# A change to a kernel

A Trainium2 kernel in Tile. Each change is traced through the code before it is run; then its result is given, and at the end why.

## The inputs

From the reference program:

~~~python
D_MODEL = 1024
BATCH = 1
SEQ = 512
DEPTH = 2
BLOCK_Q = 128
EPS = 1e-6
NEG_INF = -1e30
ROPE_THETA = 10000.0
MLA_HEADS = 8
MLA_Q_RANK = 256
MLA_KV_RANK = 128
MLA_NOPE = 64
MLA_ROPE = 32
MLA_QK = MLA_NOPE + MLA_ROPE
MLA_V = 64
SB_HEADS = 8
SB_DIM = 64
SB_WIDTH = SB_HEADS * SB_DIM
FOX_HEADS = 16
FOX_DIM = 64
FOX_WIDTH = FOX_HEADS * FOX_DIM
D_FF = ((8 * D_MODEL // 3 + 255) // 256) * 256
EVEN_IN = MLA_Q_RANK + MLA_KV_RANK + MLA_ROPE + 3 * SB_WIDTH
EVEN_OUT = MLA_HEADS * MLA_V + SB_WIDTH
ODD_IN = 3 * FOX_WIDTH + FOX_HEADS
ODD_OUT = FOX_WIDTH
DEPTH_2 = 1
N_MEM = 256
MLSTM_HEADS = 4
MLSTM_HEAD_DIM = D_MODEL // MLSTM_HEADS
MLSTM_DIM = MLSTM_HEADS * MLSTM_HEAD_DIM
MLSTM_CHUNK = 128
CONV_WIDTH = 4
SGU_GROUPS = 8
SGU_GROUP_DIM = D_MODEL // SGU_GROUPS
SGU_DIM = SGU_GROUPS * SGU_GROUP_DIM
SGU_CHUNK = 128
N_BRANCH = 2
IN_WIDTHS = (2 * MLSTM_DIM, MLSTM_DIM, MLSTM_DIM, MLSTM_HEADS, MLSTM_HEADS, SGU_DIM, SGU_DIM, N_BRANCH * D_MODEL)
def setup_inputs(seed=0):
    out = dict(first_inputs(seed))
    for name, value in second_inputs(seed + 1).items():
        if name != "x":
            out[name + "_2"] = value
    return out
def setup_inputs(seed=0):
    import zlib
    import numpy as np
    out = dict(_drawn_inputs(seed))
    spreads = {}
    factors = {'l0_mla_q_a_norm': 3.482,
     'l0_mla_q_norm': 2.677,
     'l0_mla_k_norm': 2.927,
     'norm_mix_g_2': 4.083,
     'b_gate_2': 8.0,
     'conv_b_2': 35.214,
     'mh_norm_g_2': 8.0,
     'sgu_norm_g_2': 5.923,
     'b_s_2': 5.2,
     'norm_x_g_2': 8.0,
     'norm_mem_g_2': 8.0,
     'norm_moe_g_2': 3.078,
     'b_rg_2': 29.988,
     'b_re_2': 19.912,
     'norm_f_g_2': 7.947}
    for name, (base, spread) in spreads.items():
        noise = np.random.default_rng([zlib.crc32(name.encode()), seed]).standard_normal(out[name].shape)
        drawn = base * np.exp(spread * noise) if base else spread * noise
        out[name] = __import__('jax').numpy.asarray(drawn.astype(out[name].dtype))
    for name, factor in factors.items():
        out[name] = (out[name] * factor).astype(out[name].dtype)
    return out
~~~

## The kernel

This version passes the check below. Parts that the changes do not touch are left out, as marked.

~~~python
from contextlib import ExitStack
import concourse.bass as bass
import concourse.tile as tile
from concourse import mybir
F32 = mybir.dt.float32
F32R = mybir.dt.float32r
BF = mybir.dt.bfloat16
I32 = mybir.dt.int32
U32 = mybir.dt.uint32
AF = mybir.ActivationFunctionType
ALU = mybir.AluOpType
AX = mybir.AxisListType
PSUM = bass.MemoryType.PSUM
D = 1024
# ... lines 15 to 28 left out
class K:
    def __init__(self, ctx, tc, a, o):
# ... lines 31 to 33 left out
        self.const = e(tc.tile_pool(name="const", bufs=1))
        self.rp = e(tc.tile_pool(name="rp", bufs=1))
        self.wstack = e(ExitStack())
        self.tmp = self.wstack.enter_context(tc.tile_pool(name="tmp", bufs=2))
        self.act = self.wstack.enter_context(tc.tile_pool(name="act", bufs=1))
        self.wp = self.wstack.enter_context(tc.tile_pool(name="wp", bufs=1))
        self.ps = e(tc.tile_pool(name="ps", bufs=4, space=PSUM))
        self.pt = e(tc.tile_pool(name="pt", bufs=2, space=PSUM))
        self.pa = e(tc.tile_pool(name="pa", bufs=2, space=PSUM))
# ... lines 43 to 47 left out
        nc.vector.tensor_scalar(self.ident[:], i[:], 0.0, None, op0=ALU.is_equal)
        self.identb = c.tile([128, 128], BF, name="identb")
        nc.vector.tensor_scalar(self.identb[:], i[:], 0.0, None, op0=ALU.is_equal)
        self.mask_q = c.tile([128, 128], BF, name="mask_q")
        nc.vector.tensor_scalar(self.mask_q[:], i[:], 0.0, -1e30, op0=ALU.is_gt, op1=ALU.mult)
        self.x = c.tile([128, 4, D], F32, name="x")
    def mark(self, name):
        pass
# ... lines 56 to 59 left out
    def mm(self):
        return self.ps.tile([128, 512], F32, name="mm", tag="mm")
    def tr(self):
        return self.pt.tile([128, 512], F32, name="tr", tag="tr")
    def wload(self, src, nk, C, raws=None):
        pieces = self.wpieces(src, nk, C, raws)
        p = next(pieces)
# ... lines 67 to 70 left out
    def wraw(self, src, k0, nk, C, eng=None):
        n = min(max(1, 2048 // C), nk - k0)
        raw = self.rp.tile([128, 2048], F32, name="raw", tag="raw", bufs=2)
        (eng or self.nc.sync).dma_start(raw[:, : n * C].rearrange("p (k c) -> p k c", c=C), src[:, k0:k0 + n, :])
        return raw
    def wpieces(self, src, nk, C, raws=None):
# ... lines 77 to 79 left out
        for k0 in range(0, nk, kb):
            n = min(kb, nk - k0)
            raw = raws.pop(0) if raws else self.wraw(src, k0, nk, C)
            for s0 in range(0, n, max(1, kb // 2)):
                m = min(max(1, kb // 2), n - s0)
                hi = self.wp.tile([128, 1024], F32R, name="whi", tag="whi", bufs=4)
                lo = self.wp.tile([128, 1024], F32R, name="wlo", tag="wlo", bufs=4)
                rr = raw[:, s0 * C:(s0 + m) * C]
                nc.scalar.copy(hi[:, : m * C], rr)
                nc.vector.tensor_tensor(out=lo[:, : m * C], in0=rr, in1=hi[:, : m * C].bitcast(F32), op=ALU.subtract)
                h3 = hi[:, : m * C].rearrange("p (k c) -> p k c", c=C)
                l3 = lo[:, : m * C].rearrange("p (k c) -> p k c", c=C)
                for kk in range(m):
                    out.append((k0 + s0 + kk, h3[:, kk], l3[:, kk]))
# ... lines 94 to 98 left out
        mt(ps, ahi, bhi, start=start, stop=False)
        mt(ps, ahi, blo, start=False, stop=False)
        mt(ps, alo, bhi, start=False, stop=stop)
    def ws(self, *args, **kw):
        for _ in self.ws_steps(*args, **kw):
            pass
    def ws_steps(self, src, nk, C, hT, evac, N=512):
        nj = C // 128
        ps = [None] * nj
        for piece in self.wload(src, nk, C):
            for j in range(nj):
                if piece[0][0] == 0:
                    ps[j] = self.mm()
                for k, hi, lo in piece:
                    bh, bl = hT(k)
                    self.mm3(ps[j][:, :N], hi[:, j * 128:(j + 1) * 128], lo[:, j * 128:(j + 1) * 128], bh, bl, k == 0, k == nk - 1)
                if piece[-1][0] == nk - 1:
                    evac(j, ps[j])
                yield
    def narrow(self, src, hT, evac):
        nc = self.nc
        raw = self.rp.tile([128, 2048], F32, name="raw", tag="raw", bufs=2)[:, :256].rearrange("p (k c) -> p k c", c=32)
        both = self.wp.tile([128, 1024], F32R, name="whi", tag="whi", bufs=4)[:, :512].rearrange("p (k c) -> p k c", c=64)
        nc.sync.dma_start(raw, src)
        nc.scalar.copy(both[:, :, :32], raw)
        nc.vector.tensor_tensor(out=both[:, :, 32:], in0=raw, in1=both[:, :, :32].bitcast(F32), op=ALU.subtract)
        ps = self.mm()
        for k in range(8):
            for n in range(2):
                nc.tensor.matmul(ps[:64, :], both[:, k, :], hT(k)[n], start=k + n == 0, stop=k + n == 8)
        part = self.tmp.tile([128, D], F32, name="xn", tag="xn")[:64, :512]
        nc.scalar.copy(part, ps[:64, :])
        sel = self.tmp.tile([64, 36], F32, name="sel_n", tag="sel_n", bufs=1)
        nc.vector.tensor_reduce(out=sel[:, :32], in_=self.ident[:64, :64].rearrange("p (j f) -> p f j", f=32), op=ALU.add, axis=AX.X)
        nc.vector.tensor_copy(sel[:, 32:], sel[:, 4:8])
        ps = self.mm()
        nc.tensor.matmul(ps[:36, :], sel[:], part, start=True, stop=True)
        evac(0, ps)
    def ts(self, *args, **kw):
        for _ in self.ts_steps(*args, **kw):
            pass
    def ts_steps(self, src, nk, C, hT, evac, nt=4, first=False, last=False, whole=False, fine=False, bank=None, raws=None):
        ps = [None] * nt
        n = -(-nk // 2)
# ... lines 143 to 149 left out
        pieces = self.wload(src, nk, C, raws)
        for size in sizes:
            group = [kk for _ in range(size) for kk in next(pieces)]
            for t in range(nt):
                if group[0][0] == 0:
                    ps[t] = (bank or self.mm)()
                for k, hi, lo in group:
                    ah, al = hT(k)
                    sl = slice(t * 128, (t + 1) * 128)
                    self.mm3(ps[t][:, :C], ah[:, sl], al[:, sl], hi, lo, k == 0, k == nk - 1)
                    if (whole or fine) and k % 2 and k != group[-1][0]:
                        yield
                if group[-1][0] == nk - 1:
                    evac(t, ps[t])
                yield
    def rstd(self, out, ss, n, act=False):
        nc = self.nc
        w = ss.shape[-1]
        P = ss.shape[0]
        v = self.tmp.tile([128, 8], F32, name="rs_v", tag="rs_v")[:P, :w]
        r = self.tmp.tile([128, 8], F32, name="rs_r", tag="rs_r")[:P, :w]
        q = self.tmp.tile([128, 8], F32, name="rs_q", tag="rs_q")[:P, :w]
        tt = nc.vector.tensor_tensor
        nc.vector.tensor_scalar(v, ss, 1.0 / n, EPS, op0=ALU.mult, op1=ALU.add)
# ... lines 174 to 184 left out
            nc.vector.tensor_scalar(q, q, -0.5, 1.5, op0=ALU.mult, op1=ALU.add)
            tt(out=out if act or i == 2 else r, in0=r, in1=q, op=ALU.mult)
    def bcast(self, src, n, name, pool=None, tag=None, eng=None, bufs=1):
        t = (pool or self.tmp).tile([128, n], F32, name=name, tag=tag or name, bufs=bufs)
        (eng or self.nc.gpsimd).dma_start(t[:], bass.AP(tensor=src.tensor, offset=src.offset, ap=[[0, 128], [1, n]]))
        return t
    def norm_tile(self, src, gb, n=D, act=True):
        nc = self.nc
        xn = self.tmp.tile([128, D], F32, name="xn", tag="xn")[:, :n]
        ss = self.tmp.tile([128, 1], F32, name="ss", tag="ss", bufs=4)
        nc.scalar.activation(xn, src, AF.Square, accum_out=ss[:])
        rs = self.tmp.tile([128, 1], F32, name="rs", tag="rs", bufs=4)
        self.rstd(rs[:], ss[:], n, act)
        nc.vector.scalar_tensor_tensor(xn, src, rs[:], gb, op0=ALU.mult, op1=ALU.mult)
        return xn
    def split_out(self, ps, hi, lo):
        self.nc.scalar.copy(hi, ps)
        self.nc.vector.tensor_tensor(out=lo, in0=ps, in1=hi.bitcast(F32), op=ALU.subtract)
    def to_T(self, src, nk, hi, lo, t):
        nc = self.nc
        for k0 in range(0, nk, 4):
            m = min(4, nk - k0)
            pt = self.tr()
            for k in range(m):
# ... lines 209 to 220 stand in the diff
        with self.tc.high_priority(offset=500):
            for t in range(4):
                xn[t] = self.norm_tile(self.x[:, t, :], gb[:])
                if not pinned:
                    self.to_T(xn[t], 8, hi, lo, t)
                elif t > 0:
                    self.to_T(xn[t - 1], 8, hi, lo, t - 1)
            if pinned:
                self.to_T(xn[3], 8, hi, lo, 3)
        self.nc = nc
        return lambda k: (hi[:, k], lo[:, k])
    def ffn(self, g, wgu, wdn):
        nc = self.nc
        gb = self.bcast(g, D, "gb")
        with self.tc.tile_pool(name="ff", bufs=1) as fp:
            def pair():
                return (fp.tile([128, 512], F32R, name="fhi", tag="fhi", bufs=13),
                        fp.tile([128, 512], F32R, name="flo", tag="flo", bufs=13))
            w0 = []
            for k0 in (0, 4):
                raw = self.rp.tile([128, 2048], F32, name="raw", tag="raw", bufs=2)
                nc.sync.dma_start(raw[:].rearrange("p (k c) -> p k c", c=512), wgu[0][:, k0:k0 + 4, :])
                for k in range(4):
# ... lines 244 to 250 stand in the diff
                    pg = {}
                    def evac(j, ps):
                        if j < 2:
                            sg = fp.tile([128, 512], F32, name="sg", tag="sg", bufs=3)
                            nc.scalar.activation(sg[:], ps[:], AF.Silu)
                            pg[j] = sg
                            return
                        sg = pg[j - 2]
                        hi, lo = pair()
                        nc.vector.tensor_tensor(out=sg[:], in0=sg[:], in1=ps[:], op=ALU.mult)
                        nc.scalar.copy(hi[:], sg[:])
                        nc.vector.tensor_tensor(out=lo[:], in0=sg[:], in1=hi[:].bitcast(F32), op=ALU.subtract)
                        hs.append((hi, lo))
                    if b == 0:
                        ps = [self.mm() for _ in range(4)]
                        for t in range(2):
                            sl = slice(t * 256, (t + 1) * 256)
                            for j in range(4):
                                js = slice(j * 128, (j + 1) * 128)
                                for k in range(8):
                                    bh, bl = hT(k)
                                    self.mm3(ps[j][:, sl], w0[k][0][:, js], w0[k][1][:, js], bh[:, sl], bl[:, sl], k == 0, k == 7)
                                if t == 1:
                                    evac(j, ps[j])
                    else:
                        self.ws(wgu[b], 8, 512, hT, evac)
                nk = 2 * (b1 - b0)
                for half in range(2):
# ... lines 279 to 281 left out
                    self.ts(wdn[half][:, 2 * b0:2 * b1, :], nk, 512, lambda k: (hs[k][0][:], hs[k][1][:]), evac2, last=b0 > 0 and half == 1)
    def copy(self, i, out, src, scale=None):
        if i % 2:
            if scale is None:
                self.nc.vector.tensor_copy(out, src)
            else:
                self.nc.vector.tensor_scalar(out, src, scale, None, op0=ALU.mult)
        else:
            if scale is None:
                self.nc.scalar.copy(out, src)
            else:
                self.nc.scalar.mul(out, src, scale)
    def attn_steps(self, pool, pairs):
        nc = self.nc
        po = {}
        def logits(s):
# ... lines 298 to 301 left out
            for h in range(2):
# ... lines 303 to 309 left out
                nc.scalar.activation(p[:, :n], ps[:, :n], AF.Exp, bias=nm[:], accum_out=l[:])
# ... lines 311 to 314 left out
        def turn(s, ps):
            i = s % 4
            out = []
            for h, p in enumerate(ps):
# ... lines 319 to 323 left out
                self.copy(i + h, pT[:, :n], pt[:, :n])
                out.append(pT)
            return out
        def values(s, pTs):
            v, ohi, olo = pairs[s // 4][3:]
            i = s % 4
            if i == 0:
                po[s // 4] = self.mm()
# ... lines 332 to 347 left out
    def sb_head(self, pool, q, k, v, po):
        nc = self.nc
        sps = {}
        for kb in (3, 2, 1, 0):
            n = 512 - kb * 128
            z = self.mm()
# ... lines 354 to 373 left out
            else:
                xn = self.tmp.tile([128, 2, 512], F32R, name="xn", tag="xn")
                sph, spl = xn[:, 0], xn[:, 1]
                nc.vector.tensor_copy(sph[:, :n], sp[:, :n])
                nc.vector.tensor_tensor(out=spl[:, :n], in0=sp[:, :n], in1=sph[:, :n].bitcast(F32), op=ALU.subtract)
# ... lines 379 to 412 left out
    def rope(self, pool, x, t, H):
        nc = self.nc
        g = nc.gpsimd
        c = self.cos[:, t:t + 1, :].to_broadcast([128, H, 16])
        s = self.sin[:, t:t + 1, :].to_broadcast([128, H, 16])
        r1, r2 = x[:, :, 64:80], x[:, :, 80:96]
        m = [pool.tile([128, H, 16], F32, name=f"rp{i}", tag=f"rp{i}", bufs=2) for i in range(4)]
# ... lines 420 to 423 left out
        g.tensor_tensor(out=r1, in0=m[0][:], in1=m[1][:], op=ALU.subtract)
        g.tensor_tensor(out=r2, in0=m[2][:], in1=m[3][:], op=ALU.add)
    def heads_T(self, src, H, w, dst, t, scale=None):
        nc = self.nc
        for h0 in range(0, H, 4):
# ... lines 429 to 432 left out
            self.copy(t, dst[:w, h0:h0 + m, t * 128:(t + 1) * 128], pt[:w, : m * 128].rearrange("p (h c) -> p h c", c=128), scale)
# ... lines 434 to 436 left out
    def even_(self):
        nc, a, tc = self.nc, self.a, self.tc
        ex = tc.tile_pool
# ... lines 440 to 445 left out
        for t in range(4):
            sync.dma_start(self.x[:, t, :], x3[:, t, :])
            if t == 0:
                gb = self.bcast(a["l0_attn_norm"], D, "gb", eng=sync)
# ... lines 450 to 452 left out
        hT = self.norm_T(gb, True)
# ... lines 454 to 465 left out
        with ex(name="e_act", bufs=1) as ea:
# ... lines 467 to 472 left out
            with ex(name="e_pre", bufs=1) as ep:
# ... lines 474 to 503 left out
                for g in range(2):
                    def ev_uq(t, ps):
                        x = ep.tile([128, 4, 96], F32, name="qtm", tag="qtm", bufs=4)
                        sc = ep.tile([128, 4, 96], F32, name="qsc", tag="qsc", bufs=2)
                        ss = ep.tile([128, 4], F32, name="ss4", tag="ss4", bufs=2)
# ... lines 509 to 518 left out
                    def ev_kv(t, ps):
                        x = ep.tile([128, 4, 96], F32, name="ktm", tag="qtm", bufs=4)
                        sc = ep.tile([128, 4, 96], F32, name="ksc", tag="qsc", bufs=2)
                        ss = ep.tile([128, 4], F32, name="ss4", tag="ss4", bufs=2)
# ... lines 523 to 552 left out
            with ex(name="e_at", bufs=1) as ep:
# ... lines 554 to 558 left out
                steps = self.attn_steps(ep, pairs)
                fill = rest
                for pr in range(4):
# ... lines 562 to 575 left out
                    for h in range(2):
                        hh = 2 * pr + h
# ... lines 578 to 586 left out
    def odd(self):
        nc, a, tc = self.nc, self.a, self.tc
        self.table("natural_log_exp_and_others")
        hT = self.norm_T(self.bcast(a["l1_attn_norm"], D, "gb"))
        with tc.tile_pool(name="o_act", bufs=1) as oa:
# ... lines 592 to 611 left out
            with tc.tile_pool(name="o_f", bufs=1) as of:
# ... lines 613 to 636 left out
            with tc.tile_pool(name="o_at", bufs=1) as ep:
                qk = {}
                def proj(b):
                    for n in "qk":
                        qk[n, b] = ep.tile([128, 4, 512], F32, name="f" + n, tag="f" + n, bufs=2)
                    def ev(t, ps):
                        x = tm[t % 2]
                        ss = ep.tile([128, 8], F32, name="ss8", tag="ss8", bufs=2)
# ... lines 645 to 649 left out
                        hs = slice(b * 4, b * 4 + 4)
# ... lines 651 to 683 left out
    def mixer(self):
        nc, a, tc = self.nc, self.a, self.tc
        g = nc.gpsimd
        tt = nc.vector.tensor_tensor
        stt = nc.vector.scalar_tensor_tensor
        self.table("natural_log_exp_and_others")
        hT = self.norm_T(self.bcast(a["m_norm_mix"], D, "gb"))
        with tc.tile_pool(name="m_act", bufs=1) as ma:
# ... lines 692 to 695 left out
            C = ma.tile([128, 4, 2, 257], F32, name="C", tag="C")
# ... lines 697 to 699 left out
            cb = ma.tile([128, 16], F32, name="cb")
# ... lines 701 to 711 left out
            with tc.tile_pool(name="m_if", bufs=1) as mi:
# ... lines 713 to 724 left out
                sel = mi.tile([4, 4], F32, name="sel")
# ... lines 726 to 773 left out
            with mw as mp:
                def conv(dst, blk):
                    def ev(j, ps):
                        T = blk * 4 + j
# ... lines 778 to 791 left out
                for c in range(4):
                    num = mp.tile([128, 4, 257], F32, name="num", tag="num", bufs=1)
                    ss = mp.tile([128, 4], F32, name="mss", tag="mss", bufs=2)
                    for h in range(4):
# ... lines 796 to 798 left out
                        E = mp.tile([128, 128], F32, name="E", tag="E", bufs=3)
# ... lines 800 to 829 left out
                    r = mp.tile([128, 4], F32, name="mr", tag="mr", bufs=2)
# ... lines 831 to 850 left out
                for blk in range(2):
# ... lines 852 to 854 left out
                    self.ts(a["m_w_sv"][blk], 8, 512, hT, ev_sv)
                self.mark("m.sgu")
                sgg = self.bcast(a["m_sgu_norm"], D, "gb")
                for t in range(4):
                    xs = vb[:, t, :]
                    sc = self.tmp.tile([128, D], F32, name="xn", tag="xn")
                    s1 = mp.tile([128, 1], F32, name="sgs", tag="sgs", bufs=2)
                    s2 = mp.tile([128, 1], F32, name="sgr", tag="sgr", bufs=2)
                    nc.scalar.activation(sc[:], xs, AF.Square, scale=0.5, accum_out=s1[:])
                    self.rstd(s2[:], s1[:], D)
                    nc.vector.tensor_scalar(s2[:], s2[:], 0.5, None, op0=ALU.mult)
                    stt(xs, xs, s2[:], sgg[:], op0=ALU.mult, op1=ALU.mult)
# ... lines 867 to 873 left out
                g.tensor_tensor(out=wsT[:], in0=wsT[:], in1=mk[:, None, :].to_broadcast([128, 8, 128]), op=ALU.mult)
# ... lines 875 to 879 left out
                self.mark("m.u")
                for blk in range(2):
# ... lines 882 to 887 left out
                    self.ts(a["m_w_u"][blk], 8, 512, hT, ev_u)
                def gate(w, dst, bias, after=None):
                    for blk in range(2):
                        if bias is not None:
                            gb = self.bcast(bias[blk * 512:(blk + 1) * 512], 512, *(("gb2", mp) if blk else ("gb",)))
                        def ev(t, ps):
# ... lines 894 to 896 left out
                            else:
                                tt(out=th[:], in0=ps[:], in1=gb[:], op=ALU.add)
                                nc.scalar.activation(th[:], th[:], AF.Tanh, scale=0.5)
                            d = dst(t)[:, blk * 512:(blk + 1) * 512]
                            stt(d, th[:], 1.0, d, op0=ALU.add, op1=ALU.mult)
                            if after:
                                after(blk, t)
                        self.ts(w[blk], 8, 512, hT, ev, last=after is not None)
                ya = lambda t: qT[:, t].rearrange("p a b -> p (a b)")
                self.mark("m.gates")
# ... lines 907 to 909 left out
                for blk, old in enumerate(("kT", "va")):
                    yT[blk] = ma.tile([128, 2, 4, 512], F32R, name=f"yT{blk}", tag=old)
# ... lines 912 to 916 left out
            self.cross_mem(ma.tile([128, 2, D], F32, name="mem", tag="C"))
            self.out_proj(a["m_w_out"], *[[yT[k // 4][:, i, k % 4] for k in range(8)] for i in range(2)])
    def cross_mem(self, mem):
# ... lines 920 to 922 left out
        xm = self.xstack.enter_context(self.tc.tile_pool(name="x_mem", bufs=1, side="right"))
# ... lines 924 to 926 left out
        gm = self.bcast(a["x_norm_mem"], D, "gb2", xm)
# ... lines 928 to 930 left out
    def cross(self, n1, n2, n3):
        nc, a, tc = self.nc, self.a, self.tc
        tt = nc.vector.tensor_tensor
        with tc.tile_pool(name="x_act", bufs=1) as xa:
            kT = xa.tile([128, 8, 256], F32, name="xkT")
            v = xa.tile([128, 2, D], F32, name="xv")
            qT = xa.tile([128, 8, 512], F32, name="xqT")
            mT = self.mT
            for b in range(2):
                self.ws(a["x_w_k"][b], 8, 512, mT, lambda j, ps: self.copy(j, kT[:, 4 * b + j, :], ps[:, :256]), N=256)
            for b in range(2):
                self.ts(a["x_w_v"][b], 8, 512, mT, lambda t, ps: self.copy(t, v[:, t, b * 512:(b + 1) * 512], ps[:]), nt=2)
            self.xstack.close()
            self.pieces, self.rings, self.next_piece = [], [], 0
            self.order = [(p, r) for p in range(16) for r in range(12)]
            self.total = n1 + n2 + n3
            self.n3 = n3 - 2
            self.ring(n1, "ring1", side="right")
            self.mark("x.q")
            hT = self.norm_T(self.bcast(a["x_norm_x"], D, "gb"))
            for b in range(2):
                self.ws(a["x_w_q"][b], 8, 512, hT, lambda j, ps: self.copy(j, qT[:, 4 * b + j, :], ps[:]))
            ohi, olo = self.new_T()
            self.mark("x.attn")
            def logits(s):
# ... lines 956 to 962 left out
                p = xa.tile([128, 256], F32, name="xp", tag="xp", bufs=5)
                l = xa.tile([128, 1], F32, name="xl", tag="xl", bufs=4)
                nc.scalar.activation(p[:], ps[:, :256], AF.Exp, bias=nm[:], scale=0.0625, accum_out=l[:])
# ... lines 966 to 968 left out
            def values(s, p):
                h, i = s // 4, s % 4
                if i == 0:
                    po[h] = [self.mm(), self.mm()]
# ... lines 973 to 975 left out
                pT = xa.tile([128, 256], F32, name="xpT", tag="xp", bufs=5)
                self.copy(i, pT[:], pt[:, :256])
# ... lines 978 to 989 left out
        self.ring(n2, "ring2", side="right")
        self.x_out = a["x_w_o"], [ohi[:, k] for k in range(8)], [olo[:, k] for k in range(8)]
    def piece(self):
# ... lines 993 to 1001 left out
        t = pool.tile([128, 2048], F32, name="raw", tag=tag, bufs=n)[:].rearrange("p (a b) -> p a b", a=2)
# ... lines 1003 to 1020 left out
    def ring(self, n, name, pool=None, **kw):
        self.rings.append((n, pool or self.ctx.enter_context(self.tc.tile_pool(name=name, bufs=1, **kw)), name if pool else "ring"))
        for i in range(n):
            self.piece()
    def moe(self, out):
        nc, a, tc = self.nc, self.a, self.tc
        g = nc.gpsimd
        tt = nc.vector.tensor_tensor
        stt = nc.vector.scalar_tensor_tensor
# ... lines 1030 to 1032 left out
        T, E = 64, 32
        ma = e(tc.tile_pool(name="moe_a", bufs=1, side="right"))
        code = ma.tile([128, 4, E], F32, name="code")
# ... lines 1036 to 1042 left out
        gc = ma.tile([128, 8], F32, name="gc")
        io = ma.tile([128, 128], F32, name="io")
        rowi = ma.tile([128, 1], F32, name="rowi")
        g.iota(rowi[:], pattern=[[0, 1]], base=0, channel_multiplier=1, allow_small_or_imprecise_dtypes=True)
        slot = ma.tile([128, 4, E], F32, name="slot")
        ones = ma.tile([128, 128], F32, name="ones")
        g.memset(ones[:], 1.0)
        fc = ma.tile([128, 8], F32, name="f_gain_c")
        nc.gpsimd.dma_start(fc[:], a["norm_f_c"])
        g.iota(io[:], pattern=[[1, 128]], base=1, channel_multiplier=0, allow_small_or_imprecise_dtypes=True)
        nc.gpsimd.dma_start(gc[:], a["e_norm_c"])
        pe = Pinned(nc.tensor, tc)
        def gather(sel, early=()):
            xe = []
            def rows(ps, k0, ts_, flat=False):
                for k in range(2):
                    ks = slice((k0 + k) * 128, (k0 + k + 1) * 128)
                    for t in ts_:
                        for i in range(2):
                            pe.matmul(ps[:, k * 256:(k + 1) * 256], hs[t][i][:, ks], sel(t), start=t + i == 0 and not (flat and k), stop=t + i == 4, skip_group_check=flat)
            first = [self.at() for _ in early[:2]]
            for ts_ in early:
                for k0, ps in zip((0, 2), first):
                    rows(ps, k0, ts_, True)
                yield xe
# ... lines 1068 to 1074 stand in the diff
                xe.append(xp.tile([128, 2, 256], F32, name="xe", tag="xe", bufs=4))
                for k in range(2):
                    o, col = ps[:, k * 256:(k + 1) * 256], gc[:, k0 + k:k0 + k + 1]
                    if k0 % 4:
                        ts(xe[-1][:, k, :], o, col, None, op0=ALU.mult)
                    else:
                        nc.scalar.mul(xe[-1][:, k, :], o, col)
                yield xe
        with tc.tile_pool(name="moe_r", bufs=1, side="right") as mr:
            def T_(shape, name, dt=F32):
                return mr.tile(shape, dt, name=name)
            bias = self.bcast(a["e_b"], 36, "e_bias", mr)
            wr = T_([128, 8, 36], "wr")
            nc.gpsimd.dma_start(wr[:], a["e_w_r"])
            pair, part = T_([128, 36], "pair"), T_([128, 128], "part")
            tt(out=pair[:], in0=self.ident[:, :36], in1=self.ident[:, T:T + 36], op=ALU.add)
            g.memset(part[:], 0.0)
            L = T_([128, 4, 36], "L")
            rs = T_([128, 4], "rs")
            sb = T_([128, 128], "strict_b", BF)
            ob = T_([128, 128], "ones_b", BF)
            nc.vector.tensor_scalar(sb[:], self.jp[:], 0.0, None, op0=ALU.is_gt)
            g.memset(ob[:], 1.0)
            desc = T_([128, E], "desc")
            ts(desc[:], io[:, :E], -1.0, E + 1.0, op0=ALU.mult, op1=ALU.add)
            tt(out=wr[:], in0=wr[:], in1=gc[:, :, None].to_broadcast([128, 8, 36]), op=ALU.mult)
            self.tmp = mr
            sel = ma.tile([128, 4, 2, 128], F32R, name="sel", tag="sel", bufs=1)
            def route(t):
                xt = self.x[:, t, :]
                ss = mr.tile([128, 1], F32, name="ss", tag="ss", bufs=4)
                hT = mr.tile([128, 8, 128], F32, name="rhT", tag="rhT", bufs=2)
                for k0 in (0, 4):
                    pt = self.tr()
                    for k in range(4):
                        nc.tensor.transpose(pt[:, k * 128:(k + 1) * 128], xt[:, (k0 + k) * 128:(k0 + k + 1) * 128], self.ident[:])
                    self.copy(k0 // 4 if t < 2 else 0, hT[:, k0:k0 + 4, :], pt[:].rearrange("p (k c) -> p k c", c=128))
                nc.scalar.activation(sel[:].rearrange("p t a s -> p (t a s)"), xt, AF.Square, accum_out=ss[:])
                self.rstd(rs[:, t:t + 1], ss[:], D, True)
                yield
                ps = self.at()
                for k in range(8):
                    nc.tensor.matmul(ps[k % 2 * T:k % 2 * T + 36, :128], wr[:, k, :], hT[:, k, :], start=k < 2, stop=k > 5)
                for i, p in enumerate((slice(0, 36), slice(T, T + 36))):
                    self.copy(i, part[p, :], ps[p, :128])
                yield
                nc.tensor.matmul(ps[:, 128:164], part[:], pair[:], start=True, stop=True)
                stt(L[:, t, :], ps[:, 128:164], rs[:, t:t + 1], bias[:], op0=ALU.mult, op1=ALU.add)
            self.mark("out_proj")
            for _ in self.out_steps(*self.x_out, 0, 0, 8):
                pass
            ways = [route(t) for t in range(4)]
# ... lines 1127 to 1151 stand in the diff
                red(out=m[:, r], in_=v, op=ALU.max, axis=AX.X)
                for t in range(r.start, r.stop):
                    stt(q[:, t], v[:, t - r.start], m[:, t:t + 1], desc[:, :n], op0=ALU.is_equal, op1=ALU.mult)
                red(out=j[:, r], in_=q[:, r], op=ALU.max, axis=AX.X)
                tt(out=q[:, r], in0=desc[:, None, :n].to_broadcast([128, r.stop - r.start, n]), in1=bc(j[:, r], n), op=ALU.is_equal)
            gm, v1, v2, jx = (T_([128, 4], n) for n in ("gm", "v1", "v2", "jx"))
            og, pen = (T_([128, 4, 4], n) for n in ("og", "pen"))
            em, o1, o2, cnt = (T_([128, 4, E], n) for n in ("em", "o1", "o2", "cnt"))
            cb = T_([128, 4, E], "cnt_b", BF)
            def choose(r):
                first_max(L[:, r, 0:4], 4, r, gm, og, jx)
                ts(pen[:, r], og[:, r], 2e30, -1e30, op0=ALU.mult, op1=ALU.add)
                for t in range(r.start, r.stop):
                    tt(out=em[:, t].rearrange("p (g j) -> p g j", j=8), in0=L[:, t, 4:36].rearrange("p (g j) -> p g j", j=8), in1=pen[:, t, :, None].to_broadcast([128, 4, 8]), op=ALU.min)
                first_max(em[:, r], E, r, v1, o1, jx)
                stt(em[:, r], o1[:, r], -2e30, em[:, r], op0=ALU.mult, op1=ALU.add)
# ... lines 1168 to 1184 stand in the diff
            nc.scalar.activation(ex[:], ex[:], AF.Exp)
            red(out=pg[:], in_=ex[:], op=ALU.add, axis=AX.X)
            nc.vector.reciprocal(pg[:], pg[:])
            tt(out=e2[:], in0=v2[:], in1=v1[:], op=ALU.subtract)
            nc.scalar.activation(e2[:], e2[:], AF.Exp)
            ts(dn[:], e2[:], 1.0, None, op0=ALU.add)
            nc.vector.reciprocal(dn[:], dn[:])
            tt(out=dn[:], in0=dn[:], in1=pg[:], op=ALU.mult)
            tt(out=e2[:], in0=e2[:], in1=dn[:], op=ALU.mult)
            tt(out=dn[:], in0=dn[:], in1=rs[:], op=ALU.mult)
            tt(out=e2[:], in0=e2[:], in1=rs[:], op=ALU.mult)
            tt(out=o1[:], in0=o1[:], in1=bc(dn, E), op=ALU.mult)
            tt(out=o2[:], in0=o2[:], in1=bc(e2, E), op=ALU.mult)
            tt(out=gate[:, :, :, 0:2], in0=o1[:].rearrange("p t (a b) -> p t a b", b=2), in1=o2[:].rearrange("p t (a b) -> p t a b", b=2), op=ALU.add)
            nc.vector.tensor_copy(gate[:, :, :, 2], bc(rs, E // 2))
            pc = self.at()
            for u in range(4):
                nc.tensor.matmul(pc[:, :E], ob[:], cb[:, u, :], start=u == 0, stop=u == 3)
            nc.vector.tensor_copy(tot[:], pc[:, :E])
        self.table("silu_and_others")
        mp = e(tc.tile_pool(name="moe_w", bufs=1, side="right", reuse_waits="tile"))
        self.mp, self.xp = mp, xp
        def hidden(pg, pu, gs, r, n=1):
            sg = mp.tile([128, 512], F32, name="sg", tag="sgm", bufs=1)
            nc.scalar.activation(sg[:], pg[:], AF.Silu, scale=r)
            for c in range(n):
                sl = slice(c * 512 // n, (c + 1) * 512 // n)
                stt(sg[:, sl], sg[:, sl], gs, pu[:, sl], op0=ALU.mult, op1=ALU.mult)
            return sg
        def turn(sg, n=1):
            hT = mp.tile([128, 4, 128], F32, name="hT", tag="hT", bufs=1)
            flat = hT[:].rearrange("p f s -> p (f s)")
            for c in range(n):
                pt = self.mm()
                sl = slice(c * 512 // n, (c + 1) * 512 // n)
                for f in range(sl.start, sl.stop, 128):
                    pe.transpose(pt[:, f:f + 128], sg[:, f:f + 128], self.ident[:])
                nc.scalar.copy(flat[:, sl], pt[:, sl])
            return hT
        def scatter(sel, cols, n):
            pt = self.tr()
            for t in range(4):
                pe.transpose(pt[:, t * 128:(t + 1) * 128], sel(t).bitcast(F32), self.ident[:])
            sT = mp.tile([128, 512], F32R, name="sT", tag="sT", bufs=2)
            nc.scalar.copy(sT[:], pt[:])
            pc = self.tr()
            for t in range(4):
                pe.matmul(pc[:, :n], sel(t).bitcast(F32), cols(t), start=t == 0, stop=t == 3)
# ... lines 1233 to 1235 left out
        def split_y(i, py):
            y = [mp.tile([128, 512], F32R, name=f"y{n}{i}", tag=f"y{n}" if i == 0 else t, bufs=1) for n, t in (("h", "hT"), ("l", "sgm"))]
            self.split_out(py[:], y[0][:], y[1][:])
            return slice(i * 512, (i + 1) * 512), y[0][:], y[1][:]
        def quarters(y):
            sl, yh, yl = y
            return [(slice(sl.start + c, sl.start + c + 256), yh[:, c:c + 256], yl[:, c:c + 256]) for c in (0, 256)]
# ... lines 1243 to 1253 left out
        def block_rows(j):
# ... lines 1255 to 1259 left out
            o3 = oh[:, None, :E].to_broadcast([128, 4, E])
            tt(out=pr_[:], in0=code[:], in1=o3, op=ALU.mult)
            red(out=cj[:], in_=pr_[:], op=ALU.add, axis=AX.X)
            ts(cj[:], cj[:], oh[:, E:E + 1], None, op0=ALU.subtract)
# ... lines 1264 to 1267 left out
            sel = ma.tile([128, 4, 128], F32R, name="sel_j", tag="sel", bufs=1)
            tt(out=sel[:], in0=cj[:, :, None].to_broadcast([128, 4, 128]), in1=io[:, None, :].to_broadcast([128, 4, 128]), op=ALU.is_equal)
            xe = []
            for i in range(2):
                xs = mp.tile([128, 512], F32, name="xs_j", tag=("yh", "yl")[i], bufs=1)
                ps = self.at()
                sl = slice(i * 512, (i + 1) * 512)
                for t in range(4):
                    pe.matmul(ps[:], sel[:, t, :], hs[t][0][:, sl], start=t == 0, stop=False)
                    pe.matmul(ps[:], sel[:, t, :], hs[t][1][:, sl], start=False, stop=t == 3)
                self.copy(i, xs[:], ps[:])
# ... lines 1279 to 1281 left out
                k4 = slice(4 * i, 4 * i + 4)
                xe.append(xp.tile([128, 4, 128], F32, name="xe_j", tag="xe", bufs=4))
                tt(out=xe[i][:], in0=pt[:].rearrange("p (k s) -> p k s", s=128), in1=gc[:, k4, None].to_broadcast([128, 4, 128]), op=ALU.mult)
            return (xe,) + scatter(lambda t: sel[:, t, :], lambda t: gj[:, t, :], 2)
        def block(rows, weights):
            xe, sT, gs = rows
            pg, pu = self.mm(), self.mm()
            for k in range(0, 8, 2):
                w = weights(k // 2)
                for kk in range(2):
                    for o, c in ((pg, 0), (pu, 512)):
                        pe.matmul(o[:], xe[k // 4][:, k % 4 + kk, :], w[:, kk, c:c + 512], start=k + kk == 0, stop=k + kk == 7)
            sg = hidden(pg, pu, gs[:, 0:1], gs[:, 1:2])
            hT = turn(sg)
            ys = []
            for i in range(2):
                py = self.mm()
                w = weights(4 + i)[:].rearrange("p a (b c) -> p (a b) c", c=512)
                for f in range(4):
                    pe.matmul(py[:], hT[:, f, :], w[:, f], start=f == 0, stop=f == 3)
                ys.append(split_y(i, py))
            return sT, ys
        def split():
# ... lines 1305 to 1310 left out
            stt(few[:, 0], to2[:, :, 1], 64.0, few[:, 0], op0=ALU.is_gt, op1=ALU.mult)
# ... lines 1312 to 1315 left out
            ts(few[:, 1], rowi[:].to_broadcast([128, h]), 32.0, 1 / 32, op0=ALU.is_lt, op1=ALU.mult)
            tt(out=second[:], in0=few[:, 0], in1=few[:, 1], op=ALU.mult)
            stt(second[:], rowi[:].to_broadcast([128, h]), 64.0, second[:], op0=ALU.is_ge, op1=ALU.add)
            tt(out=w[:], in0=code[:], in1=cap[:, None, :].to_broadcast([128, 4, E]), op=ALU.is_le)
            tt(out=slot[:], in0=code[:], in1=w[:], op=ALU.mult)
            s1, s2 = (slot[:].rearrange("p t (a b) -> p t a b", b=2)[:, :, :, i] for i in range(2))
            w2 = w[:, :, :h]
            stt(w2, s1, 1.0, few[:, 0:1].to_broadcast([128, 4, h]), op0=ALU.is_ge, op1=ALU.mult)
# ... lines 1324 to 1328 left out
        def further():
            q = xp.tile([128, 16, E], F32, name="ov_q", tag="xe", bufs=4)[:]
            tmp = mp.tile([128, 5, E], F32, name="ov", tag="pr_j", bufs=1)[:]
            nb, cum, one, ej, bj, cj = tmp[:, 0], tmp[:, 1], tmp[:, 2], tmp[:, 3, :16], tmp[:, 3, 16:], tmp[:, 4, :16]
            g.memset(one, 1.0)
            tt(out=cum, in0=tot[:], in1=cap[:], op=ALU.subtract)
            ts(nb, cum, 0.0, None, op0=ALU.is_gt)
            for i in (1, 2, 3):
                stt(nb, cum, 128.0 * i, nb, op0=ALU.is_gt, op1=ALU.add)
            nc.vector.tensor_tensor_scan(cum, one, nb, 0.0, op0=ALU.mult, op1=ALU.add)
            j16 = io[:, :16, None].to_broadcast([128, 16, E])
            tt(out=q, in0=cum[:, None, :].to_broadcast([128, 16, E]), in1=j16, op=ALU.is_lt)
            red(out=ej, in_=q, op=ALU.add, axis=AX.X)
            ts(ej, ej, float(E - 1), 1.0, op0=ALU.min, op1=ALU.add)
            tt(out=ohb[:, :, :E], in0=io[:, None, :E].to_broadcast([128, 16, E]), in1=ej[:, :, None].to_broadcast([128, 16, E]), op=ALU.is_equal)
            tt(out=nb, in0=cum, in1=nb, op=ALU.subtract)
            tt(out=q, in0=ohb[:, :, :E], in1=nb[:, None, :].to_broadcast([128, 16, E]), op=ALU.mult)
            red(out=bj, in_=q, op=ALU.add, axis=AX.X)
            tt(out=q, in0=ohb[:, :, :E], in1=cap[:, None, :].to_broadcast([128, 16, E]), op=ALU.mult)
            red(out=cj, in_=q, op=ALU.add, axis=AX.X)
            tt(out=bj, in0=io[:, :16], in1=bj, op=ALU.subtract)
            stt(cj, bj, 128.0, cj, op0=ALU.mult, op1=ALU.add)
# ... lines 1351 to 1358 left out
        def quad(Q):
            sel = ma.tile([128, 4, 2, 128], F32R, name="sel", tag="sel", bufs=1)
            for t in range(4):
                for p in range(2):
                    c0 = 4 * Q + 2 * p
                    ts(sel[:, t, p], io[:], slot[:, t, c0:c0 + 1], None, op0=ALU.is_equal)
                    stt(sel[:, t, p], io[:], slot[:, t, c0 + 1:c0 + 2], sel[:, t, p].bitcast(F32), op0=ALU.is_equal, op1=ALU.add)
            return sel, gather(lambda t: sel[:, t].rearrange("p a s -> p (a s)"))
        def pair(P, sel):
            sT, gs = scatter(lambda t: sel[:, t, P % 2], lambda t: gate[:, t, P, :], 3)
            if P < 2:
                nc.vector.tensor_copy(gs[T:, 0:1], gs[T:, 1:2])
            else:
                ts(gs[:, 1:2], gs[:, 1:2], gs[:, 0:1], second[:, P:P + 1], op0=ALU.subtract, op1=ALU.mult)
                tt(out=gs[:, 0:1], in0=gs[:, 0:1], in1=gs[:, 1:2], op=ALU.add)
            return sT, gs
        def parts(P):
            if P < 2:
                return [(0, T, slice(0, 1)), (T, T, slice(1, 2))]
            x = nc.values_load(regs[0:1, 33 + P:34 + P], engines=[mybir.EngineType.PE], min_val=0, max_val=1)
            return [(0, 32, bass.ds(x, 1)), (32, 32, slice(0, 1)), (64, 64, slice(1, 2))]
        last = iter(())
        def over():
            ws = [self.place() for _ in range(2)]
            n_over = nc.values_load(regs[0:1, 0:1], min_val=0, max_val=15)
            with tc.For_i(0, n_over, 1) as j:
# ... lines 1385 to 1389 left out
                for _ in self.finish(combine(sT, quarters(ys[0]) + quarters(ys[1])), 0):
                    pass
        for P in range(16):
            Q, pr = P // 2, P % 2
            if P == 15:
                norm = self.final(out, pe, fc, ones)
                next(norm)
# ... lines 1397 to 1416 left out
            if pr and Q < 7:
                xe = next(steps)
            if not pr:
                cols = pair(P + 1, sel)
            hT = turn(sg, 1 + P // 15)
# ... lines 1422 to 1428 left out
            if not pr and Q < 7:
                sel, steps = quad(Q + 1)
# ... lines 1431 to 1448 left out
                    y = [xp.tile([128, 256], F32R, name=f"y{n}x", tag="xe", bufs=4)[:] for n in "hl"]
# ... lines 1450 to 1460 left out
    def place(self):
        n, pool, tag = self.rings[0]
        return pool.tile([128, 2, D], F32, name="ring", tag=tag, bufs=n)
    def final(self, out, pe, gain, ones):
        nc, mp = self.nc, self.mp
        self.o_ss = mp.tile([128, 4, 4], F32, name="fss")
        self.tmp = mp
        self.o_out = out[0].rearrange("(t p) d -> t p d", p=128)
        rows = [self.place(), self.place()]
        self.o_rows = [rows[t // 2][:, t % 2] for t in range(4)]
        nc.vector.tensor_scalar(gain[:], gain[:], -0.5, None, op0=ALU.mult)
        gb = self.place()
# ... lines 1473 to 1481 left out
    def finish(self, steps, i):
        nc, ss = self.nc, self.o_ss
        tt = nc.vector.tensor_tensor
# ... lines 1485 to 1513 left out
    def out_proj(self, w, hi, lo, done=(0, 0)):
# ... lines 1515 to 1613 left out
~~~

## The check

Each version is built for the chip and then run in the instruction-level simulator with its race detector on. The run must end, and the outputs must be finite and agree with the reference within bounds. A version can fail by a data race, a semaphore race, a deadlock, NaN or inf, wrong values, a read of memory that it has not written, or a refusal by the build. The simulator fills memory that was never written with NaN and refuses most reads of bytes that still belong to an earlier tile. Tile gives a tile its slot at its first write; tiles of one tag take their slots in the order in which the code first writes them, while other ready work may be reordered; a deadlock over slots is found when the kernel is built.

## Change 1, to the kernel above

~~~diff
--- before.py
+++ after.py
@@ -209,12 +209,12 @@
                 nc.tensor.transpose(pt[:, k * 128:(k + 1) * 128], src[:, (k0 + k) * 128:(k0 + k + 1) * 128], self.ident[:])
             p3 = pt[:, : m * 128].rearrange("p (k c) -> p k c", c=128)
             self.split_out(p3, hi[:, k0:k0 + m, t * 128:(t + 1) * 128], lo[:, k0:k0 + m, t * 128:(t + 1) * 128])
-    def new_T(self, nk=8, N=512):
-        hi = self.act.tile([128, nk, N], F32R, name="hThi", tag="hThi")
-        lo = self.act.tile([128, nk, N], F32R, name="hTlo", tag="hTlo")
+    def new_T(self, pool=None):
+        hi = (pool or self.act).tile([128, 8, 512], F32R, name="hThi", tag="hThi")
+        lo = (pool or self.act).tile([128, 8, 512], F32R, name="hTlo", tag="hTlo")
         return hi, lo
-    def norm_T(self, gb, pinned=False):
-        hi, lo = self.new_T()
+    def norm_T(self, gb, pinned=False, pool=None):
+        hi, lo = self.new_T(pool)
         nc, xn = self.nc, {}
         if pinned:
             self.nc = Engines(nc, scalar=Pinned(self.nc.scalar, self.tc))
@@ -244,7 +244,7 @@
                     hi, lo = pair()
                     self.split_out(raw[:, k * 512:(k + 1) * 512], hi[:], lo[:])
                     w0.append((hi, lo))
-            hT = self.norm_T(gb)
+            hT = self.norm_T(gb, pool=fp)
             for (b0, b1) in ((0, 6), (6, 11)):
                 hs = []
                 for b in range(b0, b1):
@@ -1068,7 +1068,7 @@
             for k0 in range(0, 8, 2):
                 if first:
                     ps = first.pop(0)
-                    rows(ps, k0, (3,), True)
+                    rows(ps, k0, (2, 3), True)
                 else:
                     ps = self.at()
                     rows(ps, k0, range(4))
@@ -1127,25 +1127,6 @@
             for i, _ in enumerate(self.out_steps(*self.x_out, 1, 0, 8, last=True, fine=True)):
                 if 6 < i < 13:
                     next(ways[(i - 7) // 3], None)
-            self.mark("router")
-            for t in range(4):
-                if t < 3:
-                    next(ways[t + 1], None)
-                for _ in ways[t]:
-                    pass
-            for way in ways:
-                for _ in way:
-                    pass
-            self.ring(2, "raw", self.rp)
-            self.wstack.close()
-            hx = e(tc.tile_pool(name="moe_h", bufs=1, reuse_waits="tile"))
-            xp = e(tc.tile_pool(name="moe_x", bufs=1, reuse_waits="tile"))
-            hs = [[hx.tile([128, D], F32R, name=f"h{n}{t}") for n in "hl"] for t in range(4)]
-            for t in range(4):
-                xt, (hh, hl) = self.x[:, t, :], hs[t]
-                self.copy(t < 2, hh[:], xt)
-                (nc.vector if t == 1 else g).tensor_tensor(out=hl[:], in0=xt, in1=hh[:].bitcast(F32), op=ALU.subtract)
-            self.ring(self.n3, "ring3")
             def bc(t, n):
                 return t[:, :, None].to_broadcast([128, t.shape[1], n])
             def first_max(v, n, r, m, q, j):
@@ -1168,17 +1149,39 @@
                 first_max(em[:, r], E, r, v2, o2, jx)
                 tt(out=cb[:, r], in0=o1[:, r], in1=o2[:, r], op=ALU.add)
                 tt(out=cnt[:, r], in0=o1[:, r], in1=o2[:, r], op=ALU.add)
+            def place(r):
+                choose(r)
+                pr = self.mm()
+                for t in range(r.start, r.stop):
+                    for u in range(t + 1):
+                        pe.matmul(pr[:, t * E:(t + 1) * E], (sb if u == t else ob)[:], cb[:, u, :], start=u == 0, stop=u == t)
+                stt(code[:, r], pr[:, r.start * E:r.stop * E].rearrange("p (t e) -> p t e", e=E), 1.0, cnt[:, r], op0=ALU.add, op1=ALU.mult)
+                for t in range(r.start, r.stop):
+                    tt(out=sel[:, t].rearrange("p a (b s) -> p (a b) s", s=T), in0=code[:, t, :4][:, :, None].to_broadcast([128, 4, T]), in1=io[:, None, :T].to_broadcast([128, 4, T]), op=ALU.is_equal)
+            self.mark("router")
+            for t in range(4):
+                if t < 3:
+                    next(ways[t + 1], None)
+                for _ in ways[t]:
+                    pass
+                if t == 1:
+                    with tc.high_priority(offset=200):
+                        place(slice(0, 2))
+            self.ring(2, "raw", self.rp)
+            self.wstack.close()
+            hx = e(tc.tile_pool(name="moe_h", bufs=1, reuse_waits="tile"))
+            xp = e(tc.tile_pool(name="moe_x", bufs=1, reuse_waits="tile"))
+            hs = [[hx.tile([128, D], F32R, name=f"h{n}{t}") for n in "hl"] for t in range(4)]
+            for t in range(4):
+                xt, (hh, hl) = self.x[:, t, :], hs[t]
+                self.copy(t < 2, hh[:], xt)
+                (nc.vector if t == 1 else g).tensor_tensor(out=hl[:], in0=xt, in1=hh[:].bitcast(F32), op=ALU.subtract)
+            self.ring(self.n3, "ring3")
             with tc.high_priority(offset=200):
-                steps = gather(lambda t: sel[:, t].rearrange("p a s -> p (a s)"), ((0, 1), (2,)))
-                for r in (slice(0, 2), slice(2, 3), slice(3, 4)):
-                    choose(r)
-                    pr = self.mm()
-                    for t in range(r.start, r.stop):
-                        for u in range(t + 1):
-                            pe.matmul(pr[:, t * E:(t + 1) * E], (sb if u == t else ob)[:], cb[:, u, :], start=u == 0, stop=u == t)
-                    stt(code[:, r], pr[:, r.start * E:r.stop * E].rearrange("p (t e) -> p t e", e=E), 1.0, cnt[:, r], op0=ALU.add, op1=ALU.mult)
-                    for t in range(r.start, r.stop):
-                        tt(out=sel[:, t].rearrange("p a (b s) -> p (a b) s", s=T), in0=code[:, t, :4][:, :, None].to_broadcast([128, 4, T]), in1=io[:, None, :T].to_broadcast([128, 4, T]), op=ALU.is_equal)
+                steps = gather(lambda t: sel[:, t].rearrange("p a s -> p (a s)"), ((0, 1),))
+                xe = next(steps)
+                for r in (slice(2, 4),):
+                    place(r)
                     xe = next(steps)
             ex, pg, e2, dn = pen, gm, jx, v1
             tt(out=ex[:], in0=L[:, :, 0:4], in1=bc(gm, 4), op=ALU.subtract)
~~~

### Trace

1. The hunks, in order.
 - `new_T` loses `nk, N` and gains `pool`; tags `hThi`/`hTlo`, shape [128, 8, 512] F32R.
 - `norm_T` gains `pool` and passes it on.
 - `ffn` calls `norm_T(gb, pool=fp)`, so both tiles go to the `ff` pool.
 - `gather`: the pre-opened bank now finishes with tiles `(2, 3)` instead of `(3,)`.
 - The "router" block moves below `first_max` and `choose`. A new `place(r)` (PSUM tag `mm`; `code`, `sel`, `cb`, `cnt`) runs for tiles 0 and 1 at `t == 1` of the route loop.
 - The gather is opened with `((0, 1),)`, then `place(slice(2, 4))`.

2. `new_T`. The printed callers are `ohi, olo = self.new_T()` and `norm_T`; both give the same shape as before. Whether an unprinted caller, such as one in `cross_mem`, passes `nk` or `N` cannot be seen. Nothing printed breaks.

3. Space in `ffn`. Each tile is 8 × 512 × 4 = 16 KiB per partition, so `ff` grows by 32 KiB: `fhi` 26 + `flo` 26 + `sg` 6 + 32 = 90 KiB. Printed neighbours are `x` 16, `raw` 16, `whi`/`wlo` 32, `xn` 8, `gb` 4, and act's own pair 32, which makes 198 KiB plus small constants of about 2 to 3 KiB. The Trainium skill's SBUF page gives about 208 KiB usable. Some tags are unprinted, so the total cannot be closed; the printed part fits.

4. Who writes the moved `hThi` before it is read in `ffn`? `norm_T` writes it through `to_T` for t = 0..3 and returns a closure over the same tiles. The pool `fp` stays open until the last `self.ws(wgu[b], ...)`. The reads are covered.

5. `gather` with `early = ((0, 1),)`. `first = [self.at() for _ in early[:2]]` now holds one bank, not two, and `zip((0, 2), first)` yields only k0 = 0. First `next`: rows for t = 0, 1 with flat set; k = 0, t = 0, i = 0 has start, k = 1 has none. Second `next`: k0 = 0 pops the bank and runs `rows(ps, k0, (2, 3), True)`; stop falls at t + i == 4, that is t = 3, i = 1. At k0 = 2 `first` is empty, so a fresh bank receives `range(4)`.

6. Are flat accumulation bits right? The PSUM page of the Trainium skill says a first matmul clears the bits of the whole 2 KiB bank on the written quadrants. The start at k = 0 clears columns 256–511 too, so the k = 1 group overwrites first and adds afterwards, and t = 2, 3 add in both halves. For later k0 the k = 0 group is complete before k = 1 starts. Each tile is counted once, so the sum is right if its operands are.

7. Number of yields. Formerly three `next` calls: early (0,1), early (2), then `xe[0]`. Now one before the loop and one inside: early (0,1), then `xe[0]`. The generator stands at the same point afterwards. `xp` and `hs` are free names in `gather`; both are bound before the first `next(steps)`.

8. `place(slice(0, 2))` operands. `choose` reads `L[:, 0:2]`, written at the end of `route(0)` and `route(1)`, both exhausted by the end of t = 1. `pr` t = 0 takes u = 0; t = 1 takes u = 0, 1; `cb[:, 0:2]` is written by `choose`. For `place(slice(2, 4))`, t = 2 uses u = 0..2 and t = 3 uses u = 0..3, all written; the `stt` reads only columns 64–127 of the new bank. One PSUM input per vector operation, legal engines. This part closes.

9. Does anything else touch `sel` between the early and the late `place`? `sel` is one tile, `ma.tile([128, 4, 2, 128], F32R, name="sel", tag="sel", bufs=1)`. `route(t)` uses it as scratch before its first yield: `nc.scalar.activation(sel[:].rearrange("p t a s -> p (t a s)"), xt, AF.Square, accum_out=ss[:])`. That writes all 4 × 2 × 128 = 1024 columns. The order of the generators therefore decides.

10. Run it. The `out_steps` loop advances `ways[(i - 7) // 3]` for i = 7..12, that is ways 0 and 1 only, three times each at most. Router loop:
 - t = 0: `next(ways[1], None)`, then ways[0] is drained.
 - t = 1: `next(ways[2], None)` issues Square of tile 2 into `sel`; ways[1] is drained; `place(slice(0, 2))` writes `sel[:, 0]` and `sel[:, 1]`, columns 0–511.
 - t = 2: `next(ways[3], None)` runs `route(3)` for the first time, so its Square writes columns 0–1023 of `sel`, columns 0–511 included.
 - t = 3: ways[3] is drained.

11. Can priority undo this? `high_priority(offset=200)` only moves the place instructions earlier. The Square follows them in code order on the same bytes, and Tile keeps that write-after-write, so it lands last on every schedule. It is ordered, so no race arises, and the bytes belong to the same tile, so no stale-tile read is reported.

12. Is columns 0–511 rewritten before use? `place(slice(2, 4))` writes only `sel[:, 2]` and `sel[:, 3]`. `next(steps)` straight after the hx block reads `sel(0)` and `sel(1)`, now squares of tile 3's residual rows. In the old order all four routes ended before any one-hot was written. Correcting the scope of step 6: its sums are formed correctly, but from these operands.

13. Consequence. For quad 0 (experts 0–3), the 256 slot columns gather tiles 0 and 1 weighted by positive squares, where a 0/1 selection is needed. The squares and their sums are finite in fp32, and Silu stays finite, so NaN is not indicated. The printed `pair(P, sel)` scatters through `sel[:, t, P % 2]`; whether quad 0's first scatter uses this same tile is partly unprinted, but the gathered rows are wrong either way.

14. Deadlock or build refusal: `sel` keeps its one slot and no new tile is claimed inside the loop except `mm`, read and freed by the `stt`. No cycle is visible. Ranked, the clobbered `sel` is certain on every schedule; the space total and an unseen `new_T` caller are only open possibilities. The forecast is finite, wrong outputs.

Verdict before the run: it gives wrong values (chance of passing: 4 in 100).

### Result

The version produced NaN or inf.

~~~text
NonfiniteError: dt.float32@x_87_set:[[4096, 128], [1, 256]]_acted has 32678 nonfinite elements, 99.725341796875%
~~~

## Trying a fix

Steps 9 to 12 found it: `route(3)` overwrites the one-hots in `sel`. The 32678 nonfinite elements of 32768 are reported for a 256-column slice of `x` with the suffix `_acted`; overflow likely produced them, against step 13. Every scratch `Square` must precede `place(slice(0, 2))`, without advancing the shared `part` early.

~~~diff
--- before.py
+++ after.py
@@ -1161,9 +1161,10 @@
             self.mark("router")
             for t in range(4):
-                if t < 3:
+                if t < 2:
                     next(ways[t + 1], None)
                 for _ in ways[t]:
                     pass
                 if t == 1:
+                    next(ways[3], None)
                     with tc.high_priority(offset=200):
                         place(slice(0, 2))
~~~

All four `Square` writes now precede the first one-hots, and Tile keeps that order. `rhT` has two slots: route 1 is drained before route 3 takes its own. Route 3 stays at its first yield until t = 3, so `part` is not overwritten between its copies and its matmul. The early placement remains. The remaining risk is a second fault hidden in left-out lines, such as a space or slot dependence; the trace of the accumulation otherwise closes. Chance of passing: 85 in 100.

The patched version passed the check.

The run confirms that ordering all four scratch writes before the early one-hots is enough; it was not run on a chip. The patch cures the fault and keeps the early `place(slice(0, 2))`, which now also comes after the square of tile 3; the square of tile 2 already stood before it in change 1. "Every scratch `Square` must precede" holds only while `sel` is the scratch; another output tile would also do. That overflow produced the nonfinite values was not tested separately.

## Why change 1 failed

The deciding rule comes from the code and from the order that Tile keeps: of two writes to the same bytes of one tile, the later in program order stays. Before the change the same `Square` wrote `sel`, but all four routes were drained before any one-hot was written. A chip would compute from the same overwritten selection.

The trace in hindsight. Steps 9 to 12 reached the cause, and the patched version orders exactly those writes. Step 13 went wrong: "The squares and their sums are finite in fp32, and Silu stays finite, so NaN is not indicated." It looked at one product and stopped. The printed code shows the powers piling up: `nc.scalar.activation(sg[:], pg[:], AF.Silu, scale=r)`, then `stt(sg[:, sl], sg[:, sl], gs, pu[:, sl], op0=ALU.mult, op1=ALU.mult)`, then likely a scatter through a transposed `sel`, with `self.final` following. With squares in place of one-hots each factor can be large, so overflow had to be weighed, though the size of the residual is not printed.

Step 14 repeated "finite" from step 13. It also said that no new tile except `mm` is claimed inside the loop; `choose` now first writes `gm`, `em`, `cb` and others there, each under its own name, so no cycle over slots follows. The counts of 90 KiB and 198 KiB in step 3, the yields in step 7, columns 64–127 in step 8, and ways 0 and 1 in step 10 hold. The space total and the unseen `new_T` caller, left open there, did not stop the patched version, which keeps both.

To carry over. When a write is moved ahead of calls that use the same tile as scratch, run the remaining calls and see which write lands last. If a selection matrix is corrupted, follow its magnitude through every later product before calling the result finite.
